# A change to a kernel

A Trainium2 kernel in raw Bass. Each change is traced through the code before it is run; then its result is given, and at the end why.

## The inputs

From the reference program:

~~~python
D_MODEL = 2048
BATCH = 1
SEQ = 256
DEPTH = 1
MIX_WIDTH = D_MODEL
ATTN_WIDTH = MIX_WIDTH // 2
LRU_WIDTH = MIX_WIDTH - ATTN_WIDTH
HEAD_DIM = 64
N_Q_HEADS = ATTN_WIDTH // HEAD_DIM
N_KV_HEADS = 4
Q_PER_KV = N_Q_HEADS // N_KV_HEADS
WINDOW = 128
BLOCK = 128
ROPE_THETA = 10000.0
LRU_BLOCK = 64
N_LRU_BLOCKS = LRU_WIDTH // LRU_BLOCK
CONV_WIDTH = 4
CONV_PAD_LEFT = 2
CONV_PAD_RIGHT = CONV_WIDTH - 1 - CONV_PAD_LEFT
LRU_C = 8.0
PEER_HEADS = 8
PEER_QDIM = 256
PEER_HALF = PEER_QDIM // 2
N_KEYS = 128
N_EXPERTS = N_KEYS * N_KEYS
PEER_TOPK = 16
PEER_CHUNK = 128
EPS = 1e-6
NEG = -1e30
Q_COLS = N_Q_HEADS * HEAD_DIM
KV_COLS = N_KV_HEADS * HEAD_DIM
IN_COLS = Q_COLS + 2 * KV_COLS + 2 * LRU_WIDTH
DEPTH_2 = 2
N_A_LAYERS = DEPTH_2 // 2
N_B_LAYERS = DEPTH_2 - N_A_LAYERS
SSD_EXPAND = 2
SSD_D_INNER = SSD_EXPAND * D_MODEL
SSD_HEAD_DIM = 64
SSD_N_HEADS = SSD_D_INNER // SSD_HEAD_DIM
SSD_N_GROUPS = 8
SSD_HEADS_PER_GROUP = SSD_N_HEADS // SSD_N_GROUPS
def setup_inputs(seed=0):
    out = dict(first_inputs(seed))
    for name, value in second_inputs(seed + 1).items():
        if name != "x":
            out[name + "_2"] = value
    return out
def setup_inputs(seed=0):
    import zlib
    import numpy as np
    out = dict(_drawn_inputs(seed))
    spreads = {}
    factors = {'sink': 8.0,
     'fwd_ba': 8.0,
     'fwd_bx': 8.0,
     'bwd_ba': 8.0,
     'bwd_bx': 8.0,
     'g_attn_out': 4.927,
     'g_lru_out': 5.356,
     'g_ffn': 8.0,
     'ada_b_2': 6.647,
     'ln_g_2': 3.938,
     'ln_b_2': 4.016,
     'a_conv_b_2': 8.0,
     'a_D_2': 8.0,
     'a_norm_g_2': 8.0}
    for name, (base, spread) in spreads.items():
        noise = np.random.default_rng([zlib.crc32(name.encode()), seed]).standard_normal(out[name].shape)
        drawn = base * np.exp(spread * noise) if base else spread * noise
        out[name] = __import__('jax').numpy.asarray(drawn.astype(out[name].dtype))
    for name, factor in factors.items():
        out[name] = (out[name] * factor).astype(out[name].dtype)
    return out
~~~

## The kernel

This version passes the check below. Parts that the changes do not touch are left out, as marked.

~~~python
from contextlib import ExitStack
import numpy as np
import concourse.bass as bass
from concourse import mybir
ALU = mybir.AluOpType
ACT = mybir.ActivationFunctionType
AX = mybir.AxisListType
F32 = mybir.dt.float32
F32R = mybir.dt.float32r
BF16 = mybir.dt.bfloat16
U32 = mybir.dt.uint32
ds = bass.ds
P = 128
S = 256
# ... lines 15 to 31 left out
ADA = 512
DI = 4096
SG, SN, SHEADS = 8, 128, 64
XC = DI // P
BC = XC + 2 * SG
# ... lines 37 to 64 left out
STREAM = [
# ... lines 66 to 68 left out
    ("xbc", 24), ("z", 16), ("a_out", 16), ("k2", 12), ("v2", 12), ("z2", 4), ("q2", 12), ("b_out", 4),
# ... lines 70 to 76 left out
ADA_STAGES = [("up1", 2), ("down0", 3), ("up2", 2), ("down1", 3), ("up3", 2), ("down3", 3),
              ("z", 3), ("a_out", 3), ("kv2", 3)]
ADA_SEGMENT = {"down0": 2, "down1": 4, "down3": 6, "z": 7, "a_out": 1, "kv2": 3}
# ... lines 80 to 88 left out
class Chain:
    def __init__(self, eng, sem):
        self.eng, self.sem, self.n = eng, sem, 0
# ... lines 92 to 98 left out
    def wait(self, back=0):
        n = self.n - back
        self.eng.wait_ge(self.sem, n if self.offset is None else self.offset + n)
# ... lines 102 to 104 left out
    def loop_from(self, j, first, per):
        self.start, self.per = self.n, per
        self.offset = j * per - first * per
# ... lines 108 to 111 left out
def build(nc, a, out):
    ctx = ExitStack()
    with ctx:
# ... lines 115 to 119 left out
        def sem(name):
            if name not in names:
                names[name] = ctx.enter_context(nc.semaphore(name))
            return names[name]
        PS = psum("PS", [P, 8, 512])
# ... lines 125 to 150 left out
        stat = sb("stat", [P, 16])
# ... lines 152 to 214 left out
        acc_up = sb("acc_up", [P, 2, ADA], F32, experts)
        acc_down = sb("acc_down", [P, 3, ADA], F32, experts)
        st2_hi = sb("st2_hi", [P, 2, S], F32R, experts)
        st2_lo = sb("st2_lo", [P, 2, S], F32R, experts)
        gate_sum = sb("gate_sum", [P, 2, EB, 8], F32, experts)
        experts.close()
        final = ExitStack()
        row = sb("row", [P, D], F32, final)
        final.close()
        peer.close()
        ssd = ExitStack()
        for_a = ExitStack()
        a_lo = sb("a_lo", [P, XC, S], F32R, for_a)
        a_gate = sb("a_gate", [P, D], F32, for_a)
        a_product = sb("a_product", [P, TT, TILE], F32, for_a)
        for_a.close()
        for_a = ExitStack()
        a_space = sb("a_space", [P, XC, S], F32, for_a)
        a_rows = sb("a_rows", [P, 2, D], F32, for_a)
        for_a.close()
        xbc = sb("xbc", [P, BC, S], F32, ssd)
        spreading = ExitStack()
        gate_space = sb("gate_space", [P, 2, D], F32, spreading)
        ada_a = sb("ada_a", [P, 3, ADA], F32, spreading)
        ada_acc_a = sb("ada_acc_a", [P, 3, ADA], F32, spreading)
        a_bn = sb("a_bn", [P, TT, 4, 6], F32, spreading)
        a_moments = sb("a_moments", [P, TT, 2], F32, spreading)
        gate_t = sb("gate_t", [KC, 2, P], F32, spreading)
# ... lines 243 to 248 stand in the diff
        causal = sb("causal", [P, 384], F32, ssd)
        dts = sb("dts", [SHEADS, 2, S], F32, ssd)
        zt = sb("zt", [P, 2, S], F32, ssd)
        dtn = sb("dtn", [P, TT, SHEADS], F32, ssd)
        acn = sb("acn", [P, TT, SHEADS], F32, ssd)
        for_dt = ExitStack()
        w_dt = sb("w_dt", [P, KC, SHEADS], F32, for_dt)
        for_dt.close()
        sq = sb("sq", [P, 4, S], F32, ssd)
        for_dt = ExitStack()
        w_dt_hi = sb("w_dt_hi", [P, KC, SHEADS], F32R, for_dt)
        w_dt_lo = sb("w_dt_lo", [P, KC, SHEADS], F32R, for_dt)
        for_dt.close()
        cbm = sb("cbm", [P, 2, 384], F32, ssd)
        ex = sb("ex", [P, 4, 384], F32, ssd)
        ada_z = sb("ada_z", [P, 3, ADA], F32, ssd)
        ada_acc_z = sb("ada_acc_z", [P, 3, ADA], F32, ssd)
        rg = sb("rg", [P, SG * S], F32, ssd)
        decay_rows = sb("decay_rows", [P, 4, S], F32, ssd)
        decay_kept = nc.dram_tensor("decay_kept", (SHEADS, S), F32).ap()
        ssd.close()
        dil = ExitStack()
        k2T = sb("k2T", [P, DG * DH, S], F32, dil)
        v2n = sb("v2n", [P, TT, DG * DH * P], F32, dil)
        xt2_hi = sb("xt2_hi", [P, KC, S], F32R, dil)
        xt2_lo = sb("xt2_lo", [P, KC, S], F32R, dil)
        cd = sb("cd", [P, CD.n], F32, dil)
        sm2 = sb("sm2", [P, 2, 8], F32, dil)
# ... lines 277 to 302 left out
        CHUNKS = {"down0": 0, "down1": 64, "down2": 128, "down3": 192, "a_out": 256}
# ... lines 304 to 315 left out
        def st(first, second, s):
            return (first if s < 2 else second)[:, s % 2, :]
# ... lines 318 to 342 left out
        def _(sp):
# ... lines 344 to 347 left out
            def weight(name, j, u, half=0):
                first = name == STREAM[0][0] and type(j) is int
                if not first:
                    sp.wait_ge(lo_done, 4 * (j + FIRST_BODY[name]) + u - 3)
                sp.dma_start(raw[:, u, :], tile_source(name, j, u, half)).then_inc(raw_loaded[u], 16)
            for name, n in STREAM:
                if name[:-1] == "down":
                    for half in range(2):
                        with sp.Fori(8 * half, 8 * half + 8) as j:
# ... lines 357 to 359 left out
                if name == "xbc":
                    with sp.Fori(0, 10) as j:
# ... lines 362 to 364 left out
                    sp.dma_start(decay_kept, dts[:, 1, :]).then_inc(sem("decay_stored"), 16)
                    with sp.Fori(10, n) as j:
# ... lines 367 to 374 left out
                with sp.Fori(start, n) as j:
# ... lines 376 to 384 left out
        def _(pool):
# ... lines 386 to 398 left out
            def lows(name, start=0, end=None):
                if start == 0:
                    pool.wait_ge(lo_done, 4 * (FIRST_BODY[name] + 1))
                with pool.Fori(start, end or NB[name]) as j:
# ... lines 403 to 415 left out
            def ada_tiles(stage, k, buffer):
                for q in range(3):
                    ada_tile(stage, ADA_SEGMENT[stage], k, q, q, buffer)
            for quarter in range(1, QUARTERS):
                with pool.Fori(0, 16) as k:
                    for slot, segment in enumerate((0, 5)):
                        ada_tile(f"up{quarter}", segment, k, quarter - 1, slot, ada)
                down = f"down{quarter - 1 if quarter < 3 else 3}"
                with pool.Fori(0, 16) as k:
                    ada_tiles(down, k, ada)
            pool.wait_ge(sem("peer_added"), 2 * QUARTERS)
            pool.dma_start(row[:, :], a["rows"][0].partition_broadcast(P)).then_inc(sem("rows_loaded"), 16)
            pool.dma_start(w_dt[:, :, :], a["w_dt"]).then_inc(sem("w_dt_loaded"), 16)
            pool.dma_start(causal[:, :], a["causal"]).then_inc(sem("w_dt_loaded"), 16)
            lows("xbc", 0, 14)
            pool.wait_ge(sem("decay_stored"), 16)
            for n in range(4):
                load_row(n)
            lows("xbc", 14)
            pool.wait_ge(sem("mod_done"), 6)
            ada_tiles("z", 0, ada_z)
            for n in range(4, SHEADS + 6):
                if n < SHEADS:
                    pool.wait_ge(sem("decays_read"), n - 3)
                    load_row(n)
                if n >= 6 and (n - 6) % 4 < 3 and (n - 6) // 4 < 15:
                    q = (n - 6) % 4
                    ada_tile("z", ADA_SEGMENT["z"], (n - 6) // 4 + 1, q, q, ada_z)
            pool.wait_ge(sem("sums_out"), SG)
# ... lines 445 to 453 stand in the diff
                pool.dma_start(a_rows[:, r, :], a["rows"][1 + r].partition_broadcast(P)).then_inc(sem("rows_loaded"), 16)
            pool.dma_start(cd[:, :], a["cd"]).then_inc(sem("distances_loaded"), 16)
            with pool.Fori(0, 16) as k:
                ada_tiles("kv2", k, ada_k)
            pool.wait_ge(tile_used, 4 * FIRST_BODY["b_out"])
            pool.dma_start(gate_row[:, :], gates_kept[1].partition_broadcast(P)).then_inc(sem("gate_loaded"), 16)
            pool.wait_ge(sem("head_product"), DH)
            for r in range(2):
                pool.dma_start(last_rows[:, r, :], a["rows"][3 + r].partition_broadcast(P))\
                    .then_inc(sem("rows_loaded"), 16)
        @block.tensor
        def _(pe):
            def three(o, w_h, w_l, x_h, x_l, start, stop):
                pe.matmul(o, w_h, x_h, start=start, stop=False, skip_group_check=True)
                pe.matmul(o, w_h, x_l, start=False, stop=False, skip_group_check=True)
                return pe.matmul(o, w_l, x_h, start=False, stop=stop, skip_group_check=True)
            def block_product(name, j, b, o, source=(xt_hi, xt_lo)):
                for h in range(2):
                    u = 2 * b + h
                    pe.wait_ge(lo_done, 4 * j + (4 * FIRST_BODY[name] + u + 1))
                    for k in range(8):
                        w = slice(k * P, k * P + P)
                        last = three(o, w_hi[:, u, w], w_lo[:, u, w],
                                     source[0][:, 8 * h + k, :], source[1][:, 8 * h + k, :],
                                     h == 0 and k == 0, h == 1 and k == 7)
                    last.then_inc(tile_used, 1)
            def channel_blocks(name, free, before):
                with pe.Fori(0, NB[name]) as j:
# ... lines 482 to 484 left out
            def turned_blocks(name, free, before, n, between=()):
# ... lines 486 to 497 left out
                for end, work in between:
                    if end > start:
                        with pe.Fori(start, end) as j:
# ... lines 501 to 505 left out
                with pe.Fori(start, NB[name]) as j:
# ... lines 507 to 509 left out
            def step_product():
                pe.wait_ge(sem("w_dt_split"), 2)
                for k in range(KC):
                    last = three(PS[0:SHEADS, 2, 0:S], w_dt_hi[:, k, :], w_dt_lo[:, k, :], xt_hi[:, k, :], xt_lo[:, k, :],
# ... lines 514 to 703 left out
            with pe.Fori(1, 12) as j:
# ... lines 705 to 712 left out
            with pe.Fori(12, 16) as j:
# ... lines 714 to 732 left out
            def up_stage(quarter, n_before):
# ... lines 734 to 747 left out
                with pe.Fori(1, 16) as j:
# ... lines 749 to 765 left out
            def down_stage(quarter, n_before, spreading, sums):
# ... lines 767 to 791 left out
                with pe.Fori(1, 7) as j:
# ... lines 793 to 804 left out
                with pe.Fori(9, 15) as j:
# ... lines 806 to 827 left out
            def turn_steps():
                pe.wait_ge(sem("decay_done"), 1)
                for tt in range(TT):
                    t = slice(tt * P, tt * P + P)
                    pe.transpose(PS[:, 3, tt * 64:tt * 64 + 64], dts[:, 0, t], ident[0:SHEADS, 0:SHEADS])
                    last = pe.transpose(PS[:, 3, P + tt * 64:P + tt * 64 + 64], dts[:, 1, t], ident[0:SHEADS, 0:SHEADS])
# ... lines 834 to 843 left out
            def cb_group(g):
# ... lines 845 to 847 left out
                pe.matmul(PS[:, bank, 0:S], xbc[:, g + XC, 0:P], xbc[:, g + XC + SG, :],
                          start=True, stop=True, skip_group_check=True)
                pe.matmul(PS[:, bank, S:S + P], xbc[:, g + XC, P:S], xbc[:, g + XC + SG, P:S],
                          start=True, stop=True, skip_group_check=True).then_inc(sem("cb_product"), 1)
            def group_sum(g, bank=2):
                pe.wait_ge(sem("chunks_summed"), g + 1)
                if g:
                    pe.wait_ge(sem("sums_out"), g)
                pe.matmul(PS[:, bank, 0:S], ones, sq[:, 0, :], start=True, stop=True, skip_group_check=True)\
                    .then_inc(sem("group_summed"), 1)
            def first_group():
                pe.wait_ge(sem("conv_read"), 2 + XC + SG + 1)
# ... lines 860 to 868 left out
                    pe.wait_ge(sem("xd_done"), 2 * g + 2)
                if b >= 2:
                    pe.wait_ge(sem("y_added"), b - 1)
                heads = [(slice(64 * r, 64 * r + 64), (2 * b + r) % 8 * 64, (2 * b + r) % 4) for r in range(2)]
                for rows, k, m in heads:
                    pe.matmul(PS[rows, 5 + b % 2, 0:S], xd[:, g % 2, 0, k:k + 64], ex[:, m, 0:S], start=True, stop=False,
                              skip_group_check=True)
                for rows, k, m in heads:
                    pe.matmul(PS[rows, 5 + b % 2, P:S], xd[:, g % 2, 1, k:k + 64], ex[:, m, S:S + P],
                              start=False, stop=True, skip_group_check=True).then_inc(sem("y_product"), 1)
            for n in range(SHEADS):
                g, k = divmod(n, 8)
                h, b = n % 2, n // 2
                if h == 0 and b >= 2:
                    pe.wait_ge(sem("z_taken"), b - 1)
                pe.wait_ge(lo_done, 4 * FIRST_BODY["z"] + n + 1)
                for kk in range(8):
                    w = slice(kk * P, kk * P + P)
                    last = three(PS[:, z_bank[b % 2], 0:S], w_hi[:, n % 4, w], w_lo[:, n % 4, w],
                                 xt_hi[:, 8 * h + kk, :], xt_lo[:, 8 * h + kk, :],
                                 h == 0 and kk == 0, h == 1 and kk == 7)
                last.then_inc(tile_used, 1)
                if h:
                    y_pair(b)
                if n == 0:
                    pe.wait_ge(sem("ssd_ready"), 1)
                    pe.wait_ge(dve_free, 2 + DVE_BLOCKS["xbc"] + BC)
                if k == 0 and g + 1 < SG:
# ... lines 897 to 903 stand in the diff
                if i < XC:
                    pieces = [(i, g * 512, 2 * tt + g, tt) for tt in range(TT) for g in range(2)]
                else:
                    part, pair = divmod(i - XC, XC // 2)
                    pieces = [(2 * pair + k, k * 512, 4 + 2 * part + tt, tt) for k in range(2) for tt in rows]
                pe.wait_ge(stage_lo_done, CHUNKS["a_out"] + pieces[-1][0] + 1)
                for chunk, c, bank, tt in pieces:
                    y_h, y_l = (st_hi, st_lo) if chunk < 2 else (a_hi, a_lo)
                    t, o = slice(tt * P, tt * P + P), PS[:, bank, :]
                    pe.matmul(o, y_h[:, chunk, t], w_hi[:, i % 4, c:c + 512], start=chunk == 0, stop=False,
                              skip_group_check=True)
                    pe.matmul(o, y_l[:, chunk, t], w_hi[:, i % 4, c:c + 512], start=False, stop=False,
                              skip_group_check=True)
                    last = pe.matmul(o, y_h[:, chunk, t], w_lo[:, i % 4, c:c + 512], start=False, stop=chunk == XC - 1,
                                     skip_group_check=True)
                return last
            def turn_gates():
                pe.wait_ge(sem("mod_done"), 9)
                for n in range(2):
                    last = pe.transpose(PS[0:KC, 7, n * P:n * P + P], mod[:, 48 * n + 32:48 * n + 48], ident)
                last.then_inc(sem("gates_turned"), 1)
            pe.wait_ge(sem("cb_done"), SG)
            pe.wait_ge(sem("xd_done"), 2 * SG)
            pe.wait_ge(sem("sums_out"), SG - 1)
            for i in range(4 * NB["a_out"] - 2):
                if i == XC:
                    pe.wait_ge(sem("z_taken"), XC)
                    pe.wait_ge(sem("sums_out"), SG)
                if i == XC + XC // 2:
# ... lines 933 to 939 stand in the diff
                    ada_sum("z", 3, ada_acc_z)
                if i == 6:
                    turn_gates()
            norm_tile(62, (0,))
            norm_tile(63, (0,)).then_inc(sem("first_rows"), 1)
            norm_tile(62, (1,)).then_inc(tile_used, 1)
            norm_tile(63, (1,)).then_inc(tile_used, 1)
            turn(3)
            turned_blocks("k2", act_free, ACT_BLOCKS["k2"], 3)
            ada_sum("a_out", 3, ada_acc_a)
            pe.wait_ge(act_free, 2 + ACT_BLOCKS["k2"] + 24)
            def turn_shifted(c):
                if c >= 4:
                    pe.wait_ge(xt_lo_done, 4 * KC + c - 3)
                for tt in range(TT):
                    last = pe.transpose(PS[:, 4 + c % 4, tt * P:tt * P + P], X[:, tt, c * P:c * P + P], ident)
                last.then_inc(xt_turned, 1)
            for g in range(2 * DG):
                if g >= 2:
                    pe.wait_ge(sem("v2_out"), g - 1)
                def between(i):
                    t = 8 * g + i
                    if t == 21:
                        pe.wait_ge(sem("mod_done"), 10)
                        ada_sum("kv2", 3, ada_acc_k)
                    if 26 <= t < 26 + KC:
                        if t == 26:
                            pe.wait_ge(sem("x4_done"), 1)
# ... lines 968 to 1055 left out
        def _(act):
            def high(body, u, first=False):
                act.wait_ge(raw_loaded[u], 16 * (body + 1))
                if not first:
                    act.wait_ge(tile_used, 4 * body + u - 3)
                act.activation(w_hi[:, u, :], raw[:, u, :], ACT.Copy).then_inc(hi_done, 1)
            def bodies(name, evac=None, start=0, n=None, last=False):
                n = NB[name] if n is None else n
                with act.Fori(start, start + n) as j:
# ... lines 1065 to 1091 left out
            def first_root():
                act.activation(stat[:, 10:11], stat[:, 11:12], ACT.Sqrt)
# ... lines 1094 to 1096 left out
            for tt in range(TT):
                act.wait_ge(x_loaded[tt], 16)
                act.activation(PS[:, 0:4, :].rearrange("p b n -> p (b n)"), X[:, tt, :], ACT.Square,
                               accum_out=stat[:, tt:tt + 1]).then_inc(sem("x_squared"), 1)
                act.wait_ge(sem("x_squared"), tt + 1)
            act.wait_ge(params_loaded, 16)
            root(stat[:, 2:4], stat[:, 0:2], 1.0 / D, "eps").then_inc(sem("rms_root"), 1)
            def first_high(c):
                if c % 4 == 2:
                    high(0, c // 4, first=True)
            turned(0, lambda c: pc[:, PC["g_mix"] + c:PC["g_mix"] + c + 1], ahead=first_high)
            act.wait_ge(sem("lam_ready"), 1)
            act.activation(spl[:, 1, :], spl[:, 1, :], ACT.Exp).then_inc(sem("lam_exp"), 1)
# ... lines 1110 to 1123 left out
            def decays(step):
# ... lines 1125 to 1127 left out
                if step % (2 * LC) < LC:
                    act.activation(aa[:, dr, c, :], rr[:, dr, c, :], ACT.Exp,
# ... lines 1130 to 1168 left out
            def probs(n):
# ... lines 1170 to 1172 left out
                act.activation(sm[:, n, 1, :], sm[:, n, 1, :], ACT.Exp).then_inc(sem("sink_exp"), 1)
                for i in range(4):
                    last = act.activation(pr[:, i, :], sc[:, i, :], ACT.Exp, bias=sm[:, n, 0, i:i + 1],
# ... lines 1176 to 1183 left out
            def row_squares(tt):
                act.wait_ge(sem("attn_out"), 4 * tt + 4)
                act.activation(y_scrap, yn[:, tt, :], ACT.Square, accum_out=stat[:, tt:tt + 1])\
# ... lines 1187 to 1207 left out
            root(stat[:, 2:4], stat[:, 0:2], 1.0 / QC, "eps").then_inc(sem("rms_root"), 1)
# ... lines 1209 to 1219 left out
            def half_squares(tt, half, before=0):
                act.wait_ge(sem("x_half"), before + 2 * half + tt + 1)
                act.activation(PS[:, 2 * tt:2 * tt + 2, :].rearrange("p b n -> p (b n)"),
                               X[:, tt, half * TILE:half * TILE + TILE], ACT.Square,
                               accum_out=stat[:, 14 * half + tt:14 * half + tt + 1]).then_inc(sem("x_squared"), 1)
# ... lines 1225 to 1240 left out
            root(stat[:, 2:4], stat[:, 0:2], 1.0 / D, "eps").then_inc(sem("rms_root"), 1)
# ... lines 1242 to 1259 left out
            act.activation(pick[:, :, :], pick[:, :, :], ACT.Exp).then_inc(sem("pick_exp"), 1)
# ... lines 1261 to 1270 left out
            def up_stage(quarter):
# ... lines 1272 to 1277 left out
                with act.Fori(0, 15) as j:
# ... lines 1279 to 1291 left out
            def down_stage(quarter, more=False):
# ... lines 1293 to 1297 left out
                with act.Fori(0, 7) as j:
# ... lines 1299 to 1305 left out
                with act.Fori(9 if quarter == 3 else 8, 15) as j:
# ... lines 1307 to 1312 left out
                        stage_hid(quarter + 1, u, u)
            up_stage(1)
            down_stage(0)
            up_stage(2)
            down_stage(1)
            up_stage(3)
            down_stage(2, more=True)
            down_stage(3)
            half_squares(0, 1, 4)
            high(FIRST_BODY["xbc"], 2)
            half_squares(1, 1, 4)
            act.wait_ge(sem("sums_added"), 2)
            root(stat[:, 2:4], stat[:, 0:2], 1.0 / D, "eps").then_inc(sem("rms_root"), 1)
            high(FIRST_BODY["xbc"], 3)
            act.wait_ge(sem("mod_done"), 6)
            act.wait_ge(sem("gain_done"), 1)
            balanced(2, gain, mod[:, 0:KC])
            act.sem_inc(sem("conv_read"), 2)
            def silu(i, b):
                act.wait_ge(sem("conv_done"), i + 1)
                act.activation(one(xbc, i), cbuf[:, b, :], ACT.Silu,
                               bias=pc[:, ds(i + PC["a_conv_b"], 1)]).then_inc(sem("conv_read"), 1)
            def convolved_body(j):
                for u in range(4):
                    high(j + (FIRST_BODY["xbc"] + 1), u)
                    if u >= 2:
                        silu(2 * j + (u - 2), u - 2)
            act.wait_ge(sem("w_dt_loaded"), 32)
# ... lines 1341 to 1347 stand in the diff
                convolved_body(j)
            act.wait_ge(sem("decay_done"), 1)
            act.wait_ge(sem("dt_turned"), 1)
            act.activation(dtn[:, :, :].rearrange("p a s -> p (a s)"), PS[:, 3, 0:P], ACT.Copy)
            act.activation(acn[:, :, :].rearrange("p a s -> p (a s)"), PS[:, 3, P:2 * P], ACT.Copy)\
                .then_inc(sem("dtn_done"), 1)
            with act.Fori(8, NB["xbc"]) as j:
                convolved_body(j)
            act.wait_ge(sem("conv_read"), BC + 2)
            act.wait_ge(sem("dtn_done"), 1)
            act.sem_inc(sem("ssd_ready"), 1)
            def decay_exp(n):
                act.wait_ge(sem(f"decay_loaded{n % 4}"), 16 * (n // 4 + 1))
                if n >= 4:
                    act.wait_ge(sem("y_product"), n // 2 * 2 - 2)
                e, row = ex[:, n % 4, :], decay_rows[:, n % 4, :]
                act.activation(e[:, 0:S], row, ACT.Relu, scale=-1.0, bias=acn[:, 0, n:n + 1])
                act.activation(e[:, S:384], row[:, P:S], ACT.Relu, scale=-1.0, bias=acn[:, 1, n:n + 1])\
                    .then_inc(sem("decays_read"), 1)
                act.wait_ge(sem("decays_read"), n + 1)
                act.activation(e, e, ACT.Exp, scale=-1.0).then_inc(sem("decays_taken"), 1)
            def squares(g, chunks, gated):
                act.wait_ge(sem("y_gated"), gated)
                return act.activation(sq[:, chunks, :], xbc[:, 4 * g + chunks.start:4 * g + chunks.stop, :], ACT.Square)
            decay_exp(0)
            for n in range(SHEADS):
                g, k = divmod(n, 8)
                if n + 1 < SHEADS:
                    decay_exp(n + 1)
                high(FIRST_BODY["z"] + n // 4 + 1, n % 4)
                if n % 2:
                    b = n // 2
                    act.wait_ge(tile_used, 4 * FIRST_BODY["z"] + n + 1)
                    if b >= 2:
                        act.wait_ge(sem("y_gated"), b - 1)
                    act.activation(zt[:, b % 2, :], PS[:, z_bank[b % 2], 0:S], ACT.Tanh, scale=0.5).then_inc(act_free, 1)
                if k == 3 and g:
                    squares(g - 1, slice(0, 4), 4 * g).then_inc(sem("group_squared"), 1)
                if n == 57:
                    act.wait_ge(sem("root_inverted"), 4)
                    act.activation(rg[:, 0:4 * S], rg[:, 0:4 * S], ACT.Sqrt).then_inc(sem("group_root"), 1)
                if n == 61:
                    act.wait_ge(sem("ssd_normed"), 2)
# ... lines 1391 to 1396 stand in the diff
            act.wait_ge(tile_used, 4 * f)
            for i in range(4 * NB["a_out"]):
                for c in ((2, 3) if i == 0 else (i + 3,)):
                    if c < XC:
                        act.wait_ge(sem("ssd_normed"), c + 1)
                        act.activation(a_hi[:, c, :], xbc[:, c, :], ACT.Copy).then_inc(stage_hi_done, 1)
                high(f + 1 + i // 4, i % 4)
                if i == 4:
                    act.wait_ge(sem("root_inverted"), SG)
                    act.activation(rg[:, 4 * S:], rg[:, 4 * S:], ACT.Sqrt).then_inc(sem("group_root"), 1)
                if i == 7:
                    act.wait_ge(sem("gates_turned"), 1)
                    act.activation(gate_t[:, :, :], PS[0:KC, 7, 0:2 * P].rearrange("p (n c) -> p n c", c=P), ACT.Copy)\
                        .then_inc(sem("gates_out"), 1)
            act.wait_ge(sem("ln_moments"), 1)
            root(stat[:, 6:8], a_moments[:, :, 1], 1.0, "ln_eps").then_inc(sem("ln_root"), 1)
            act.wait_ge(sem("ln_scale"), 1)
            def normed_columns(c):
                if c in PIECE_AT:
                    columns = slice(PIECE_AT[c] * 512, PIECE_AT[c] * 512 + 512)
                    act.activation(X[:, 0, columns], X[:, 0, columns], ACT.Identity, scale=stat[:, 8:9], bias=stat[:, 2:3])\
                        .then_inc(sem("x_normed"), 1)
            balanced(3, pc[:, PC["ln_g"]:PC["ln_g"] + KC], pc[:, PC["ln_b"]:PC["ln_b"] + KC], normed_columns)
            bodies("k2", lambda i, b: act.activation(
                one(k2T, i), PS[:, b, 0:S], ACT.Copy).then_inc(act_free, 1))
            f = FIRST_BODY["v2"]
            def values_out(g):
                act.wait_ge(tile_used, 4 * f + 8 * g + 8)
# ... lines 1425 to 1452 left out
            def head_exp(h):
                act.wait_ge(sem("head_max"), h + 1)
                act.activation(sc2[:, 0:384], sc2[:, 0:384], ACT.Exp, bias=sm2[:, h % 2, 2:3],
                               accum_out=sm2[:, h % 2, 4:5])
                act.activation(sc2[:, 384:1152], sc2[:, 384:1152], ACT.Exp, bias=sm2[:, h % 2, 3:4],
# ... lines 1458 to 1490 left out
            root(stat[:, 6:8], moments[:, :, 1], 1.0, "ln_eps").then_inc(sem("ln_root"), 1)
        @block.vector
        def _(dve):
# ... lines 1494 to 1498 left out
            def bodies(name, evac=None):
                with dve.Fori(0, NB[name]) as j:
# ... lines 1501 to 1509 left out
            def banks(first, n):
                return PS[:, first:first + n, :].rearrange("p b n -> p (b n)")
# ... lines 1512 to 1524 left out
                        dve.wait_ge(xt_lo_done, KC * n + c - 1)
                    link.post(dve.tensor_scalar(xtmp[:, c % 2, :], PS[:, c % 8, 0:S], scale(c), bias(c),
                                                ALU.mult, ALU.add))
                shifted(0)
                for c in range(KC):
                    if c + 1 < KC:
                        shifted(c + 1)
                    link.wait(1 if c + 1 < KC else 0)
                    dve.tensor_tensor(xt_lo[:, c, :], xtmp[:, c % 2, :], xt_hi[:, c, :].bitcast(F32), ALU.subtract)\
                        .then_inc(xt_lo_done, 1)
            def balanced(n, scale, bias, ahead=None):
                for c in range(KC):
                    if ahead:
                        ahead(c)
                    if c % 2 == 0:
                        dve.wait_ge(xt_hi_done, KC * n + c + 1)
                        if c:
                            dve.wait_ge(xt_lo_done, KC * n + c - 1)
                        link(dve.tensor_scalar(xtmp[:, 0, :], PS[:, c % 8, 0:S], scale[:, c:c + 1], bias[:, c:c + 1],
                                               ALU.mult, ALU.add))
                    else:
                        dve.wait_ge(sem("xt_full"), 8 * (n - 2) + c // 2 + 1)
                        dve.wait_ge(xt_hi_done, KC * n + c + 1)
                    dve.tensor_tensor(xt_lo[:, c, :], xtmp[:, c % 2, :], xt_hi[:, c, :].bitcast(F32), ALU.subtract)\
                        .then_inc(xt_lo_done, 1)
            def row_norms(n):
                dve.wait_ge(sem("rms_root"), n)
                link(dve.reciprocal(stat[:, 12:14], stat[:, 2:4]))
# ... lines 1553 to 1573 stand in the diff
                    part()
            def convolve(o, src, weight, centre):
                link(dve.tensor_scalar(o, src, weight(centre), None, ALU.mult))
                for t in range(4):
                    d = t - centre
                    if d < 0:
                        link(dve.scalar_tensor_tensor(o[:, -d:S], src[:, 0:S + d], weight(t), o[:, -d:S], ALU.mult, ALU.add))
                    if d > 0:
                        link(dve.scalar_tensor_tensor(o[:, 0:S - d], src[:, d:S], weight(t), o[:, 0:S - d], ALU.mult, ALU.add))
            dve.memset(stat[:, 11:12], 1.0).then_inc(sem("root_operand"), 1)
            dve.sem_inc(dve_free, 2)
            dve.wait_ge(consts_loaded, 16)
            dve.wait_ge(params_loaded, 16)
            row_norms(1)
            def first_low(c):
                if c % 4 == 3:
                    low(0, c // 4)
            turned(0, lambda c: pc[:, PC["g_mix"] + c:PC["g_mix"] + c + 1], ahead=first_low)
            lam = pc[:, PC["lam"]:PC["lam"] + 2 * LC]
            link(dve.tensor_scalar(spl[:, 0, :], lam, -1.0, None, ALU.mult))
            dve.scalar_tensor_tensor(spl[:, 1, :], lam, -1.0, lam, ALU.mult, ALU.min).then_inc(sem("lam_ready"), 1)
            dve.wait_ge(sem("lam_exp"), 1)
            softplus(spl[:, 5, :], spl[:, 0, :], spl[:, 1, :], spl[:, 2, :], spl[:, 3, :], spl[:, 4, :])
            link(dve.tensor_scalar(half_b[:, :], pc[:, PC["gate_b"]:PC["gate_b"] + 4 * LC], 0.5, None, ALU.mult))
            link(dve.tensor_scalar(spl[:, 6, :], spl[:, 5, :], 8.0, None, ALU.mult))
            dve.tensor_scalar(spl[:, 7, :], spl[:, 5, :], -8.0, None, ALU.mult).then_inc(sem("spl_done"), 1)
            def recurrent(i, b):
                convolve(one(convT, i), PS[:, b, 0:S], lambda t: pc[:, ds(4 * i + (PC["conv_w"] + t), 1)], 2)
# ... lines 1602 to 1728 left out
            dve.tensor_tensor(stat[:, 0:2], stat[:, 0:2], stat[:, 14:16], ALU.add).then_inc(sem("sums_added"), 1)
# ... lines 1730 to 1799 left out
            def key_rows(n, n_before, base, r, first=False):
                if not first:
                    dve.wait_ge(sem("gates_spread"), n + (n_before + 1))
                def match(o, first, w, row):
                    shape = [P, 4, w, 2]
                    return dve.tensor_tensor(o, iota2[:, first:first + w, :].unsqueeze(1).to_broadcast(shape),
# ... lines 1806 to 1830 left out
            def mod_add(first, n, column, sums):
                dve.wait_ge(sem("ada_summed"), sums)
                return dve.tensor_tensor(mod[:, first:first + n], PS[:, 7, column:column + n],
                                         pc[:, PC["ada_b"] + first:PC["ada_b"] + first + n], ALU.add)
            def up_stage(quarter, n_before, next_spread=None):
# ... lines 1836 to 1846 left out
                with dve.Fori(0, 3) as j:
# ... lines 1848 to 1851 left out
                with dve.Fori(3, 15) as j:
# ... lines 1853 to 1885 left out
            def down_stage(quarter, n_before=0, spreading=False, sums=None, products=True, next_spread=None, more=False):
# ... lines 1887 to 1902 left out
                first = 1 if spreading else 3
                with dve.Fori(0, first) as j:
# ... lines 1905 to 1911 left out
                with dve.Fori(first, 7) as j:
# ... lines 1913 to 1915 left out
                with dve.Fori(8, 15) as j:
# ... lines 1917 to 1942 left out
            for r in range(2):
                key_rows(r, 0, 0, r, first=True)
            dve.wait_ge(lo_done, 4 * (FIRST_BODY["up0"] + POOL_BODIES + 1))
            with dve.Fori(POOL_BODIES, NB["up0"]) as j:
# ... lines 1947 to 1958 left out
            dve.tensor_tensor(stat[:, 0:2], stat[:, 0:2], stat[:, 14:16], ALU.add).then_inc(sem("sums_added"), 1)
# ... lines 1960 to 1963 left out
            link(dve.tensor_copy(rstd3, stat[:, 12:14]))
            dve.wait_ge(sem("gain_done"), 1)
            def last_down_work(c):
                if c == 8:
                    low(FIRST_BODY["xbc"], 3)
                if c in (10, 12):
                    ada_product("down3", 15, c // 2 - 4, ada, acc_down)
            balanced(2, gain, mod[:, 0:KC], last_down_work)
            dve.wait_ge(sem("w_dt_high"), 1)
            for half in range(2):
                k = slice(half * 8, half * 8 + 8)
                dve.tensor_tensor(w_dt_lo[:, k, :], w_dt[:, k, :], w_dt_hi[:, k, :].bitcast(F32), ALU.subtract)\
                    .then_inc(sem("w_dt_split"), 1)
            def convolved_body(j):
                for b in range(2):
                    i = 2 * j + b
                    dve.wait_ge(tile_used, 4 * j + (4 * FIRST_BODY["xbc"] + 2 * b + 2))
                    dve.wait_ge(sem("conv_read"), i + 1)
                    convolve(cbuf[:, b, :], PS[:, b, 0:S], lambda t: pc[:, ds(4 * i + (PC["a_conv_w"] + t), 1)], 3)
                    dve.sem_inc(dve_free, 1)
                    dve.sem_inc(sem("conv_done"), 1)
            def rows_scaled(tt):
                dve.wait_ge(sem("rows_loaded"), 16)
                dve.scalar_tensor_tensor(X[:, tt, :], X[:, tt, :], rstd3[:, tt:tt + 1],
                                         row[:, :], ALU.mult, ALU.mult).then_inc(sem("x3_done"), 1)
            hp = slice(0, SHEADS)
            convolved_body(0)
            dve.wait_ge(sem("dt_product"), 1)
            link(dve.tensor_scalar(dtt[:, 1, :], PS[hp, 2, 0:S], pc[hp, PC["dt_bias"]:PC["dt_bias"] + 1], None, ALU.add))
            dve.scalar_tensor_tensor(dtt[:, 0, :], dtt[:, 1, :], -1.0, dtt[:, 1, :], ALU.mult, ALU.min).then_inc(sem("dt_abs"), 1)
# ... lines 1994 to 2008 stand in the diff
                rows_scaled(tt)
            with dve.Fori(6, 22) as j:
                link.loop_from(j, 6, 8)
                convolved_body(j)
            link.end(16)
            def scaled_group(g):
                dve.wait_ge(sem("xs_turned"), g + 1)
                if g >= 2:
                    dve.wait_ge(sem("y_product"), 8 * (g - 1))
                for tt in range(TT):
                    dve.tensor_tensor(xd[:, g % 2, tt, :].rearrange("p (h d) -> p h d", d=64),
                                      PS[:, (0 if g else 5) + tt, :].rearrange("p (h d) -> p h d", d=64),
                                      dtn[:, tt, 8 * g:8 * g + 8].unsqueeze(2).to_broadcast([P, 8, 64]), ALU.mult)\
                        .then_inc(sem("xd_done"), 1)
            def masked_group(g):
                dve.wait_ge(sem("cb_product"), g + 1)
                dve.tensor_tensor(cbm[:, g % 2, :], PS[:, 0 if g else 4, 0:384], causal[:, :], ALU.mult)\
                    .then_inc(sem("cb_done"), 1)
            dve.wait_ge(sem("dtn_done"), 1)
            scaled_group(0)
            dve.wait_ge(sem("w_dt_loaded"), 32)
            masked_group(0)
            with dve.Fori(22, NB["xbc"]) as j:
                link.loop_from(j, 22, 8)
                convolved_body(j)
            link.end(2)
            dve.wait_ge(sem("ssd_ready"), 1)
            link(dve.memset(ada_acc_z[:, :, :], 0.0))
# ... lines 2037 to 2054 left out
                    .then_inc(sem("y_gated"), 1)
# ... lines 2056 to 2059 left out
            def inverted_sum(g, bank=2):
                dve.wait_ge(sem("group_summed"), g + 1)
                o = rg[:, S * g:S * g + S]
                dve.tensor_scalar(o, PS[:, bank, 0:S], 1.0 / 512, LN_EPS, ALU.mult, ALU.add).then_inc(sem("sums_out"), 1)
                dve.wait_ge(sem("sums_out"), g + 1)
# ... lines 2065 to 2071 left out
            def chunk_low(c):
                dve.wait_ge(stage_hi_done, CHUNKS["a_out"] + c + 1)
# ... lines 2074 to 2081 left out
            for n in range(SHEADS):
# ... lines 2083 to 2085 left out
                if n + 1 < SHEADS:
# ... lines 2087 to 2090 left out
                if n == 63:
                    inverted_sum(SG - 2)
# ... lines 2093 to 2097 left out
                if k == 2 and g + 1 < SG:
# ... lines 2099 to 2101 left out
                if k == 6 and g + 1 < SG:
                    masked_group(g + 1)
                if k == 7 and g and g < SG - 1:
# ... lines 2105 to 2110 left out
            chunk_sums(SG - 1)
# ... lines 2112 to 2117 left out
            f = FIRST_BODY["a_out"]
            A_PARTS = ((0, 1024, 0, 2), (1024, 512, 4, 1), (1536, 512, 6, 1))
            def part_product(part, tt):
                first, n, bank, step = A_PARTS[part]
# ... lines 2122 to 2126 left out
                link(dve.tensor_tensor(a_product[:, tt, 0:n], banks(bank + step * tt, step), a_gate[:, first:first + n], ALU.mult))
            def part_added(part, tt):
                first, n, bank, step = A_PARTS[part]
                x = X[:, tt, first:first + n]
                link(dve.scalar_tensor_tensor(x, x, ALPHA, a_product[:, tt, 0:n], ALU.mult, ALU.add))
            def part_moments(part, tt):
                first, n, bank, step = A_PARTS[part]
                for c in range(first // 512, (first + n) // 512):
# ... lines 2135 to 2141 left out
            products_at = [int(i >= 4 and i < 62 and i % 6 != 5) for i in range(4 * NB["a_out"])]
            for i in range(4 * NB["a_out"]):
# ... lines 2144 to 2150 left out
                if i == 2:
                    inverted_sum(SG - 1, 5)
# ... lines 2153 to 2156 left out
                for _ in range(products_at[i]):
                    ada_product("a_out", products // 3, products % 3, ada_a, ada_acc_a)
# ... lines 2159 to 2170 left out
            link(dve.reciprocal(stat[:, 8:10], stat[:, 6:8]))
            dve.scalar_tensor_tensor(stat[:, 2:4], a_moments[:, :, 0], -1.0, stat[:, 8:10], ALU.mult, ALU.mult)\
                .then_inc(sem("ln_scale"), 1)
            def normed_columns(c):
                if c in PIECE_AT:
                    columns = slice(PIECE_AT[c] * 512, PIECE_AT[c] * 512 + 512)
                    dve.tensor_scalar(X[:, 1, columns], X[:, 1, columns], stat[:, 9:10], stat[:, 3:4], ALU.mult, ALU.add)\
# ... lines 2178 to 2193 left out
            def product_bodies(name, start, end, first_k):
                with dve.Fori(start, end) as j:
# ... lines 2196 to 2314 left out
            link(dve.tensor_scalar(stat[:, 2:4], moments[:, :, 0], -1.0, None, ALU.mult))
            dve.wait_ge(sem("rows_loaded"), 80)
            def centred(tt, half):
                c = slice(half * TILE, half * TILE + TILE)
                link.post(dve.scalar_tensor_tensor(X[:, tt, c], X[:, tt, c], stat[:, 2 + tt:3 + tt], last_rows[:, 0, c],
                                                   ALU.add, ALU.mult))
            def finished(tt, half):
                c = slice(half * TILE, half * TILE + TILE)
                dve.scalar_tensor_tensor(X[:, tt, c], X[:, tt, c], stat[:, 8 + tt:9 + tt], last_rows[:, 1, c],
# ... lines 2324 to 2327 left out
            link(dve.reciprocal(stat[:, 8:10], stat[:, 6:8]))
# ... lines 2329 to 2335 left out
def lay_out(i):
# ... lines 2337 to 2360 left out
    o["w_dt"] = c(a_in[:, DI + BC * P:].reshape(KC, P, SHEADS).transpose(1, 0, 2))
    w = i["a_out_w_2"][0].reshape(XC, P, D)
    narrow = w[:, :, TILE:].reshape(XC // 2, 2, P, 2, 512).transpose(3, 0, 2, 1, 4).reshape(XC, P, TILE)
    o["a_out"] = c(np.concatenate([w[:, :, :TILE], narrow]))
# ... lines 2365 to 2447 left out
~~~

## The check

Each version is built for the chip and then run in the instruction-level simulator with its race detector on. The run must end, and the outputs must be finite and agree with the reference within bounds. A version can fail by a data race, a semaphore race, a deadlock, NaN or inf, wrong values, a read of memory that it has not written, or a refusal by the build. The simulator fills memory that was never written with NaN and refuses most reads of bytes that still belong to an earlier tile. The race detector takes semaphore waits and drains, with what follows from them, as order. Queue order serves between TensorE's matmuls and transposes, except in the row-tile case below; on another engine it does not order a compute instruction's write after an earlier compute instruction's read, whatever the distance. It also counts as data races, when nothing orders them, two engines on one PSUM bank and 32-partition quadrant, reads included; two matmuls from different row tiles of one tiling mode into one bank and quadrant; and two Pool instructions in which different Q7 cores both read or both write the same 16 partitions, the cores being counted from each operand's start partition. A wait on an engine's compute instruction covers its earlier compute instructions. Most reads of SBUF or PSUM bytes last written under another tensor's name are refused, padding included.

## Change 1, to the kernel above

~~~diff
--- before.py
+++ after.py
@@ -243,6 +243,7 @@
         spreading.close()
         stepping = ExitStack()
         dtt = sb("dtt", [SHEADS, 5, S], F32, stepping)
+        dtp = PS[0:SHEADS, 4:6, :].rearrange("p b (i s) -> p (b i) s", s=S)
         cbuf = sb("cbuf", [P, 2, S], F32, stepping)
         stepping.close()
         xd = sb("xd", [P, 2, TT, 512], F32, ssd)
@@ -445,9 +446,11 @@
             ada_tiles("a_out", 0, ada_a)
             pool.wait_ge(sem("gates_out"), 1)
             pool.dma_start(gates_kept.rearrange("n (c p) -> c n p", p=P), gate_t[:, :, :]).then_inc(sem("gates_stored"), 16)
+            for k in (1, 2):
+                ada_tiles("a_out", k, ada_a)
             pool.wait_ge(sem("gates_stored"), 16)
             pool.dma_start(a_gate[:, :], gates_kept[0].partition_broadcast(P)).then_inc(sem("gate_loaded"), 16)
-            with pool.Fori(1, 16) as k:
+            with pool.Fori(3, 16) as k:
                 ada_tiles("a_out", k, ada_a)
             pool.wait_ge(sem("ln_moments"), 1)
             for r in range(2):
@@ -897,7 +900,7 @@
                     turn_group(g + 1)
                 if k == 4 and g + 1 < SG:
                     cb_group(g + 1)
-                if k == (6 if g + 1 < SG else 5) and g:
+                if k == 6 and g:
                     group_sum(g - 1)
             def norm_tile(i, rows=range(TT)):
                 pe.wait_ge(lo_done, 4 * FIRST_BODY["a_out"] + i + 1)
@@ -933,7 +936,7 @@
                     pe.wait_ge(sem("y_added"), XC)
                     pe.wait_ge(sem("gates_out"), 1)
                 norm_tile(i).then_inc(tile_used, 1)
-                if i == 1:
+                if i == 3:
                     pe.wait_ge(sem("y_added"), XC - 1)
                     group_sum(SG - 1, 5)
                     pe.wait_ge(sem("z_taken"), XC - 1)
@@ -1341,7 +1344,7 @@
             act.activation(w_dt_hi[:, :, :], w_dt[:, :, :], ACT.Copy).then_inc(sem("w_dt_high"), 1)
             convolved_body(0)
             act.wait_ge(sem("dt_abs"), 1)
-            act.activation(dtt[:, 0, :], dtt[:, 0, :], ACT.Exp).then_inc(sem("dt_exp"), 1)
+            act.activation(dtp[:, 0, :], dtt[:, 0, :], ACT.Exp).then_inc(sem("dt_exp"), 1)
             act.activation(stat[0:SHEADS, 12:13], pc[0:SHEADS, PC["a_log"]:PC["a_log"] + 1], ACT.Exp)\
                 .then_inc(sem("dt_exp"), 1)
             with act.Fori(1, 8) as j:
@@ -1391,6 +1394,7 @@
                     for s in range(2):
                         act.activation(st_hi[:, s, :], xbc[:, s, :], ACT.Copy).then_inc(stage_hi_done, 1)
                 if n == 62:
+                    act.wait_ge(sem("group_summed"), SG - 1)
                     squares(SG - 1, slice(0, 2), XC - 2)
             squares(SG - 1, slice(2, 4), XC).then_inc(sem("group_squared"), 1)
             f = FIRST_BODY["a_out"]
@@ -1553,21 +1557,24 @@
                 for tt in range(TT):
                     last = dve.tensor_scalar(diag[:, tt, :], ident, stat[:, 12 + tt:13 + tt], None, ALU.mult)
                 last.then_inc(sem("diag_done"), 1)
-            def softplus_parts(o, x, e, t1, t2, t3):
+            def softplus_parts(o, x, e, t1, t2, t3, twin=None):
                 def first():
                     link(dve.tensor_scalar(t1, e, 2.0, None, ALU.add))
                     link(dve.reciprocal(t1, t1))
+                    if twin is not None:
+                        link(dve.tensor_tensor(twin, t1, e, ALU.mult))
                     link(dve.tensor_tensor(t1, t1, e, ALU.mult))
-                    link(dve.tensor_tensor(t2, t1, t1, ALU.mult))
+                    link(dve.tensor_tensor(t2, t1, t1 if twin is None else twin, ALU.mult))
                     link(dve.tensor_scalar(t3, t2, 1.0 / 17, None, ALU.mult))
                     for n in range(15, 9, -2):
                         link(dve.scalar_tensor_tensor(t3, t3, 1.0 / n, t2, ALU.add, ALU.mult))
                 def second():
                     for n in range(9, 1, -2):
                         link(dve.scalar_tensor_tensor(t3, t3, 1.0 / n, t2, ALU.add, ALU.mult))
-                    link(dve.scalar_tensor_tensor(t3, t3, 1.0, t1, ALU.add, ALU.mult))
-                    link(dve.tensor_scalar(t1, x, 0.0, None, ALU.max))
-                    link(dve.scalar_tensor_tensor(o, t3, 2.0, t1, ALU.mult, ALU.add))
+                    other = t1 if twin is None else twin
+                    link(dve.scalar_tensor_tensor(t3, t3, 1.0, other, ALU.add, ALU.mult))
+                    link(dve.tensor_scalar(other, x, 0.0, None, ALU.max))
+                    link(dve.scalar_tensor_tensor(o, t3, 2.0, other, ALU.mult, ALU.add))
                 return first, second
             def softplus(*operands):
                 for part in softplus_parts(*operands):
@@ -1994,15 +2001,16 @@
             convolved_body(1)
             mod_add(36, 12, 0, 6).then_inc(sem("mod_done"), 1)
             dve.wait_ge(sem("dt_exp"), 2)
-            first, second = softplus_parts(dts[:, 0, :], dtt[:, 1, :], dtt[:, 0, :], dtt[:, 2, :], dtt[:, 3, :], dtt[:, 4, :])
+            first, second = softplus_parts(dts[:, 0, :], dtt[:, 1, :], dtp[:, 0, :], dtt[:, 0, :], dtp[:, 2, :], dtt[:, 2, :],
+                                           dtp[:, 1, :])
             first()
             convolved_body(2)
             second()
             link(dve.tensor_scalar(stat[hp, 13:14], stat[hp, 12:13], -1.0, None, ALU.mult))
             convolved_body(3)
-            link(dve.tensor_scalar(dtt[:, 2, :], dts[:, 0, :], stat[hp, 13:14], None, ALU.mult))
-            link(dve.memset(dtt[:, 3, :], 1.0))
-            dve.tensor_tensor_scan(dts[:, 1, :], dtt[:, 3, :], dtt[:, 2, :], 0.0, ALU.mult, ALU.add)\
+            link(dve.tensor_scalar(dtp[:, 0, :], dts[:, 0, :], stat[hp, 13:14], None, ALU.mult))
+            link(dve.memset(dtt[:, 0, :], 1.0))
+            dve.tensor_tensor_scan(dts[:, 1, :], dtt[:, 0, :], dtp[:, 0, :], 0.0, ALU.mult, ALU.add)\
                 .then_inc(sem("decay_done"), 1)
             for tt in range(TT):
                 convolved_body(4 + tt)
~~~

### Trace

1. The hunks, in order.
 - Hunk 1 adds `dtp`, a view of PSUM banks 4 and 5 on partitions 0..63. With `s=S` = 256, slices 0 and 1 are the halves of bank 4, and slices 2 and 3 those of bank 5.
 - Hunk 2 (Pool) issues `a_out` ada tiles k=1,2 before the wait on `gates_stored`. The loop then starts at 3.
 - Hunk 3 (PE) moves `group_sum(6)` from n=61 to n=62.
 - Hunk 4 (PE) moves `group_sum(7, 5)`, the `z_taken` wait and `ada_sum("z", ...)` from i=1 to i=3.
 - Hunk 5 (ACT) writes the step exponential to `dtp[:, 0]`.
 - Hunk 6 (ACT) adds a wait on `group_summed` >= 7 at n=62.
 - Hunk 7 gives `softplus_parts` an optional `twin`.
 - Hunk 8 places the DVE operands in `dtt` and `dtp`, the scan's inputs included.

2. Legality of the operands. The Trainium skill's PSUM page allows at most one PSUM tensor input per VectorE instruction; a second would read as zeros. The call gives x=`dtt1`, e=`dtp0`, t1=`dtt0`, t2=`dtp2`, t3=`dtt2`, twin=`dtp1`.
 - `t1 = e + 2`: one PSUM input. `reciprocal(t1)`: none.
 - `twin = t1 * e`: SBUF and PSUM. `t1 = t1 * e`: the same.
 - `t2 = t1 * twin`: SBUF and PSUM. Without the twin substitution this would still be legal, both inputs then being SBUF.
 - `t3 = t2 / 17`: one PSUM input. `(t3 + 1/n) * t2`: SBUF and PSUM.
 - `(t3 + 1) * other`: SBUF and PSUM. `other = max(x, 0)`: SBUF input. `o = t3 * 2 + other`: SBUF and PSUM.
 - The scan reads `dtt[:, 0]` and `dtp[:, 0]`: one PSUM input.
 
 All PSUM writes, ACT's included, are fp32, as the write-dtype rule wants. All operands start at partition 0. No instruction has two PSUM inputs.

3. Values. `twin` is computed before `t1` is overwritten, from the same operands, so both hold e/(e+2). t2 is its square. In `second`, `other` is the twin, still e/(e+2), then reused for max(x,0). `e` has its last read in `first`, so rewriting `dtp[:, 0]` with dt times -exp(a_log) loses nothing. `dtt[:, 0]` is free for the 1.0 memset, since t1's last read is in `t2 = t1 * twin`. The scan receives ones as first operand and the products as second, as before. The other caller, `softplus(*operands)`, passes six operands, so `twin` is None and its sequence is the old one.

4. Order inside the softplus. Every step goes through `link(...)`, the completion chain, the added one included. Does the extra link upset the loop counts? `loop_from` uses `self.n` as its start and takes only `j * per - first * per` as offset; the extra link lies in straight-line code before `loop_from(j, 6, 8)`, and each body keeps its 8. The count simply moves up by one.

5. Who else touches banks 4 and 5? Before this, `balanced(2, ...)` reads `PS[:, c % 8, 0:S]` on ACT and DVE, c=12 and 13 last for these banks. DVE waits `xt_hi_done` for c=15, which covers ACT's earlier reads, then later posts `dt_abs`. ACT waits `dt_abs` >= 1 before writing `dtp[:, 0]`, so DVE's reads of bank 4 and its own are both ordered. DVE waits `dt_exp` >= 2 before it touches `dtp`, so ACT's write is complete and bank 4 is not shared. It also orders the rewrite of `dtt[:, 0]` after ACT's read.

6. Could PE write those banks during the softplus? The convolution uses banks 0 and 1, the step product bank 2, the turned steps bank 3, `mod_add` bank 7. Group 0 uses bank 4 for cb and 5, 6 for the turned x. `first_group` opens with `conv_read` >= 2+32+8+1 = 43. That needs silu 40, hence DVE's convolution of chunk 40, far after the scan, which follows `convolved_body(3)`. The scan's own completion is carried by `decay_done`: ACT waits for it before its loop from j=8, whose silus raise `conv_read` to 43. Thus a wait on 43 also follows the scan's read of bank 4. Whether `turn_group(0)` is called inside `first_group` is in lines left out; DVE reads its result only after body 21.

7. Hunk 2. The question is whether `a_gate` is now held back by something that itself needs `a_gate`. Tile k=2 needs the slot of k=1 freed, hence products 3..5. `products_at` is 1 at i = 4, 6, 7, 8, 9, 10, so six products are done by i=10. `a_gate` is used in `part_product(0, ...)`, whose banks 0..3 are complete only after `norm_tile(31)`. The load therefore falls about twenty tiles earlier. The `gates_out` wait, met at ACT i=7, still precedes the store, and the `gates_stored` wait still precedes the load. Tiles 0, 1, 2, 3..15 are each issued once, in order. The body of `ada_tile` is left out, but it already takes both plain and loop-register k.

8. Hunks 3 and 6. At n=62 PE posts `tile_used` and then `group_sum(6)` reads `sq[:, 0, :]`. ACT's `high` at n=62 waits `tile_used` >= 4*FIRST_BODY["z"] + 63, which covers PE n=62's product but not the later `group_sum`. `squares(7, slice(0, 2))` then overwrites `sq[:, 0:2]`. Is that a write over an open read? The added wait `group_summed` >= 7 precedes it and is met only by `group_sum(6)`, the seventh. DVE's reads in `chunk_sums(6)` are covered too, through `chunks_summed` >= 7.

9. Does that wait close a cycle? PE at n=62 needs lo of z tile 62 (ACT's `high` at n=58), `z_taken` >= 30, `sums_out` >= 6 (DVE n=55) and `chunks_summed` >= 7. The last depends on ACT's group square at n=59. In the passing kernel PE waited for it at n=61, so DVE reached it without PE's tiles 62 and 63. ACT's work behind the new wait is the squares without an increment, and then n=63, whose `high` needs PE's tile 63. So `chunk_sums(6)` cannot depend on work behind the wait. DVE's `inverted_sum(6)` at n=63 waits `group_summed` >= 7, posted at PE n=62, and the a_out stage's `sums_out` >= 7 still guards bank 2.

10. Hunk 4. DVE calls `inverted_sum(SG - 1, 5)` at i=2 and waits there for `group_summed` >= 8, now posted after `norm_tile(3)`. Can PE get through tile 3 while DVE stands at i=2? It needs lo of tile 3 and `stage_lo_done` >= 256+4, chunk 3. ACT's high for tile 3 is made at z n=63. ACT copies chunks 2 and 3 to `a_hi` at i=0 and chunk 4 at i=1. The DVE lines 2144 to 2150, which hold the chunk lows, stand before the i=2 call but are left out. If DVE keeps ACT's schedule, chunk 3's low is done at i=0, or at i=1 with one step of lag. Only a lag of three steps would block, and no printed line shows one.

11. Banks of the moved block. `norm_tile(2)` and `(3)` write banks 0..3, `group_sum(7, 5)` bank 5 after `y_added` >= 31, which frees pair 30's bank, and the z ada sum comes after `z_taken` >= 31. `turn_gates` at i=6 still follows. ACT's root at i=4 waits `root_inverted` >= 8, fed by DVE i=2, and PE's posting at i=3 does not need ACT's i=4. The order of the sum before its evacuation is unchanged.

12. Weighing. No printed line yields a fault. The riskiest new access is ACT's overwrite of `sq[:, 0:2]` against the later `group_sum(6)`, closed by `act.wait_ge(sem("group_summed"), SG - 1)`. The PSUM scratch is closed by the `dt_abs`, `dt_exp` and `decay_done` waits. What remains is a possible stall at DVE i=2 against PE i=3, resting on unseen lines, with ACT's printed schedule speaking against it. The forecast is that the version passes.

Verdict before the run: it passes the check (chance of passing: 80 in 100).

### Result

The version passed the check. It also gave the right result on a Trainium2 chip.

## Why change 1 passed

A near version failed with a data race:

~~~text
RaceCondition: Single-core race (core 0)
WRITE(sq) without proper synchronization with prior op READ(sq) which is PE instruction #16961, but this WRITE is only synchronized with PE instructions through #16960.
Prior Instruction I-9686 :  PE Matmult wait:S[sums_out]>=6 out=[dt.float32@PS_set+1024:[[4096, 128], [1, 256]]] in=[dt.float32@sq_set:[[1024, 128], [1, 256]], dt.float32@cc_set+128:[[400, 128], [1, 128]]] start_tensor_calc=True stop_tensor_calc=True tile_size=(128, 128) tile_position=(0, 0)  update:S[group_summed]++1
[cut]
~~~

From that version to this one:

~~~diff
--- before.py
+++ after.py
@@ -1395,4 +1395,5 @@
                         act.activation(st_hi[:, s, :], xbc[:, s, :], ACT.Copy).then_inc(stage_hi_done, 1)
                 if n == 62:
+                    act.wait_ge(sem("group_summed"), SG - 1)
                     squares(SG - 1, slice(0, 2), XC - 2)
             squares(SG - 1, slice(2, 4), XC).then_inc(sem("group_squared"), 1)
~~~

The place most easily broken is ACT's `squares(SG - 1, slice(0, 2), XC - 2)` at n=62, which writes `sq[:, 0:2]` while PE's `group_sum(6)` may still be reading `sq[:, 0, :]`.

In the passing kernel `group_sum(6)` ran at n=61, before tile 62's product. ACT's `high` at n=62 waits for `tile_used` >= 4*FIRST_BODY["z"] + 63, the increment of that product. By the check's rule, a wait on an engine's compute instruction covers its earlier compute instructions, so the read was covered.

With `if k == 6 and g:` the sum comes after tile 62's increment, so that wait no longer reaches it. The added `act.wait_ge(sem("group_summed"), SG - 1)` waits for 7, and the seventh increment is on `group_sum(6)` itself.

The near version lacks only that line. Its message names a PE Matmult with `wait:S[sums_out]>=6`, reading `sq`, writing `PS_set+1024` (bank 2) and updating `group_summed`: this is `group_sum(6)`. The write is synchronized through #16960 and the read is #16961, one instruction short. The message does not print the writing instruction; it is likely the n=62 squares.

The new wait closes no cycle, since PE's sum needs `chunks_summed` >= 7, fed by ACT's square at n=59, ahead of the wait.

The trace in hindsight. The forecast was right. Step 8 decided it: it asked whether the squares overwrite an open read, found that `tile_used` "covers PE n=62's product but not the later `group_sum`", and closed it with the line that the near version lacks. Step 9 rightly ruled out a deadlock from that wait.

Step 10 rested on left-out DVE lines for the chunk lows ("If DVE keeps ACT's schedule"), and did not trace who makes tile 3's lo. Step 9's "DVE n=55", step 6's `turn_group(0)` and step 7's body of `ada_tile` also lean on lines not printed. The pass settles the stall doubt of step 10 and the PSUM scratch of steps 5 and 6 for the simulator; the separate chip run gave the right result.

To carry over. When a matmul that reads a buffer moves past the instruction whose increment the buffer's next writer waits for, recheck which increment now covers that read, and whether a wait added for it can be met without work queued behind it.
